# A change to a kernel

A Trainium2 kernel in raw Bass. Each change is traced through the code before it is run; then its result is given, and at the end why.

## The inputs

From the reference program:

~~~python
D_MODEL = 1024
BATCH = 1
SEQ = 512
DEPTH = 2
N_MIXERS = 2
POOL_WINDOWS = (2, 4, 8, 16)
N_POOL_GROUPS = len(POOL_WINDOWS)
POOL_GROUP_DIM = D_MODEL // N_POOL_GROUPS
HEAD_DIM = 64
N_HEADS = D_MODEL // HEAD_DIM
DIL_CONFIGS = ((128, 1), (512, 4), (2048, 16))
N_DIL_GROUPS = len(DIL_CONFIGS)
ATTN_WIDTH = N_HEADS * HEAD_DIM
QKV_WIDTH = N_DIL_GROUPS * 3 * ATTN_WIDTH
D_FF = 2816
MACARON_WEIGHT = 0.5
ALPHA = (2.0 * DEPTH) ** 0.25
BETA = (8.0 * DEPTH) ** -0.25
LN_EPS = 1e-5
MASK_VALUE = -1e30
N_A = DEPTH // 2
N_B = DEPTH - N_A
N_META = 16
A_EXPAND = 128
A_HEADS = D_MODEL // A_EXPAND
A_DV = D_MODEL // A_HEADS
A_CHUNK = 64
B_HEADS = 16
B_HDIM = D_MODEL // B_HEADS
Q_BLOCK = 128
FG_BIAS_INIT = 2.0
D_FF_2 = ((8 * D_MODEL // 3 + 63) // 64) * 64
CONV_W = 3
EPS = 1e-6
_drawn_inputs = setup_inputs
def setup_inputs(seed=0):
    out = dict(first_inputs(seed))
    for name, value in second_inputs(seed + 1).items():
        if name != "x":
            out[name + "_2"] = value
    return out
def setup_inputs(seed=0):
    import zlib
    import numpy as np
    out = dict(_drawn_inputs(seed))
    spreads = {}
    factors = {}
    for name, (base, spread) in spreads.items():
        noise = np.random.default_rng([zlib.crc32(name.encode()), seed]).standard_normal(out[name].shape)
        drawn = base * np.exp(spread * noise) if base else spread * noise
        out[name] = jnp.asarray(drawn.astype(out[name].dtype))
    for name, factor in factors.items():
        out[name] = (out[name] * factor).astype(out[name].dtype)
    return out
~~~

## The kernel

This version passes the check below. Parts that the changes do not touch are left out, as marked.

~~~python
from contextlib import ExitStack
import numpy as np
import concourse.bass as bass
from concourse import mybir
F32 = mybir.dt.float32
F32R = mybir.dt.float32r
ACT = mybir.ActivationFunctionType
ALU = mybir.AluOpType
AX_X = mybir.AxisListType.X
P = 128
D = 1024
KD = D // P
# ... lines 13 to 35 left out
NI = S // R4
# ... lines 37 to 75 left out
def constants():
# ... lines 77 to 85 left out
    steps = np.abs(i - np.arange(NI)[None, :])
    n = 3 * HEADS
    slopes = 2.0 ** (-8.0 * np.arange(1, n + 1) / n)
    near = np.where(steps <= DIL[1][0], -4.0 * steps, MASKED)
    same = np.where(steps % 4 == 0, -4.0 * steps, MASKED)
# ... lines 91 to 106 left out
def plan():
# ... lines 108 to 133 left out
    def add(kind, counts={}, **more):
        lead = stages[-1].get("lead", 0) if stages else 0
        held = [st["halved"] for st in stages if "halved" in st][-1:] or [0]
        stages.append(dict(kind=kind, led=max(0, lead - AHEAD), held=held[0], **at, **more))
        for key, n in counts.items():
            at[key + "0"] += n
    def down(kind, units, chunks, lead, **more):
        halved = LATE[len(chunks)]
        sums = dict(q=1 + 2 * (KD + halved), p=KD + halved) if kind == "project" else \
            dict(j=1 + KD + halved, w=KD + halved)
        add(kind, dict(u=units, t=KD, z=halved, e=halved * len(chunks), **sums, **more.pop("counts")),
            chunks=chunks, halved=halved, lead=lead, **more)
    def project(source, src0, chunks, coef, l, j, lead, early=0):
# ... lines 147 to 161 left out
    ffn1(0, 0, lead=4)
# ... lines 163 to 165 left out
    ffn1(0, 2, lead=4)
    ffn1(1, 0, lead=4)
    add("attend1", dict(u=9 * KD, t=9 * KD))
    project("att", 0, (KD,), 1.0, 1, 1, lead=4, early=RING)
    ffn1(1, 2, lead=4)
    outs = ("norm00",)
    add("renorm", inputs(*outs), outs=outs, tok=T, lead=4)
# ... lines 173 to 257 left out
def build(nc, wstream, xT, metaT, params, consts, out):
    with ExitStack() as ctx:
# ... lines 260 to 461 left out
        def beside(st, k, tile=None, split=None):
            two = (3, 6) if st["kind"] == "project2" else (2, 5)
# ... lines 464 to 479 left out
        def square_buffer(st, h, k):
            c = half_cols(st["tok"], h)
            if st["kind"] == "renorm":
# ... lines 483 to 490 left out
        def follower(st):
            return STAGES[STAGES.index(st) + 1]
# ... lines 493 to 548 left out
        def input_of(st):
            return y_f if follower(st)["kind"] == "glu2" else mix
# ... lines 551 to 601 left out
        def _(pe):
# ... lines 603 to 623 left out
            def first_units(st, count, tok):
# ... lines 625 to 631 left out
                if st["kind"] == "hgrn":
# ... lines 633 to 637 left out
                ahead = (KD // 2 if st["kind"] == "glu2" else 0) if between else KD
# ... lines 639 to 680 left out
            def pack(st, i, up):
# ... lines 682 to 700 left out
                elif up:
# ... lines 702 to 809 left out
                    pe.wait_ge(s_in, in0 + k + 1)
                    for a, c0, cols in halves(st["tok"]):
                        m = products(early_bank(st, n) + a, (st["u0"] + n) % RING, k, src, st.get("src0", 0) + k, c0, cols,
                                     k == 0, k == KD - 1)
                if ks[-1] == KD - 1:
                    m.then_inc(s_unit, 1)
            def begin_high(st, n, ks):
                (hi, _), _, in0 = out_source(st)
                if ks[0] == 0:
                    pe.wait_ge(s_lo, st["u0"] + n + 1)
                for k in ks:
                    pe.wait_ge(s_hhi, in0 + k + 1)
                    for a, c0, cols in halves(st["tok"]):
                        for w in (w_hi, w_lo):
                            pe.matmul(ps[:, early_bank(st, n) + a, 0:cols], w[:, (st["u0"] + n) % RING, k, :],
                                      hi[:, k, c0:c0 + cols], start=k == 0 and w is w_hi, stop=False)
            def begin_low(st, n, ks):
                (_, lo), s_in, in0 = out_source(st)
                for k in ks:
                    pe.wait_ge(s_in, in0 + k + 1)
                    for a, c0, cols in halves(st["tok"]):
                        pe.matmul(ps[:, early_bank(st, n) + a, 0:cols], w_hi[:, (st["u0"] + n) % RING, k, :],
                                  lo[:, k, c0:c0 + cols], start=False, stop=False)
            def project(st):
                chunks, tok, halved = st["chunks"], st["tok"], st["halved"]
                src, s_in, in0 = out_source(st)
                full = KD - halved
                steps = squared = 0
                square_steps = (17, 19, 21) if halved == 1 else range(18, 18 + KD)
                for n in range(st["early"] if src != (att_hi, att_lo) else 0):
                    begin(st, n, range(KD - 1, KD))
                free = ()
                if before(st)["kind"] == "glu":
                    b, m = quad_of(before(st), KF // 2 - 1), pack_of(before(st), KF // 2 - 1, 1)
                    free = ((M["silu"], 3 * b + 2), (M["add"], 3 * m - 2), (M["add"], 3 * m + 3))
                for n in range(st["early"], full):
                    pe.wait_ge(s_evac, st["t0"] + min(n - RING + 1 + (st["early"] > 0 and tok == S), full))
                    if n < len(free):
                        pe.wait_ge(*free[n])
                    k0 = 0
                    for c, kn in enumerate(chunks):
                        u = st["u0"] + len(chunks) * n + c
                        unit(u, u % RING, n % RING, tok, src, k0 + st.get("src0", 0), kn, c == 0, c == len(chunks) - 1,
                             ready=(s_in, in0 + k0 + 1) if n == 0 else None)
                        k0 += kn
                for h in range(2):
                    c0, width = half_of(tok, h)
                    for n in range(full, KD):
                        if h == 0:
                            pe.wait_ge(s_evac, st["t0"] + min(n - RING + 1 + (st["early"] > 0 and tok == S), full))
                        k0 = 0
                        for c, kn in enumerate(chunks):
                            u = st["u0"] + len(chunks) * n + c
                            if h == 0:
                                pe.wait_ge(s_lo, u + 1)
                            for k in range(kn):
                                m = products(2 * (n % RING) + h, u % RING, k, src, st.get("src0", 0) + k0 + k,
                                             c0, width, k0 + k == 0, k0 + k == sum(chunks) - 1)
                                if k == kn - 1:
                                    m.then_inc(s_unit if h else s_ua, 1)
# ... lines 870 to 875 stand in the diff
                            k0 += kn
                if st.get("outs"):
                    squares_of(st, 0, range(squared, KD))
# ... lines 879 to 884 stand in the diff
                    between.append(lambda: squares_of(st, 1, range(KD)))
            def sums_of(st, h):
                full = KD - st["halved"]
                if st["kind"] == "project":
                    if not st["n0"]:
                        pe.wait_ge(s_init, 5 * 16)
                    for q in range(2):
                        pe.wait_ge(s_sum, st["q0"] + 2 * full + 2 * st["halved"] * (h + 1) + q)
                        pe.matmul(ps[:, 2 + h if q else mean_bank(st, h), 0:S // 2], mean_w[:, :],
                                  sums[:, q, half_cols(S, h)], start=True, stop=True).then_inc(s_stat, 1)
                else:
                    if st["halved"] == 1:
                        pe.wait_ge(s_evac, st["t0"] + 6)
                    elif h == 0:
                        pe.wait_ge(s_za, st["z0"] + 2)
                    else:
                        pe.wait_ge(s_evac, st["t0"] + 6)
                    pe.wait_ge(s_sum2, st["j0"] + 1 + full + st["halved"] * (h + 1))
                    pe.matmul(ps[:, h, 0:st["tok"] // 2], mean_w[:, :], sums[:, 1, half_cols(st["tok"], h)],
                              start=True, stop=True)\
                        .then_inc(s_rst, 1)
            def squares_of(st, h, tiles):
                for k in tiles:
                    pe.wait_ge(s_sqr, st["s0"] + KD * h + k + 1)
# ... lines 909 to 915 stand in the diff
                for n in range(RING, KD):
                    u, t = st["u0"] + n, st["t0"] + n
                    pe.wait_ge(s_evac, t - RING + 1)
                    unit(u, u % RING, n % RING, S, x_src, 0, KD)
            def pool_group(st):
                for v in range(2):
                    u = st["u0"] + v
                    pe.wait_ge(s_lo, u + 1)
                    for w in range(KD):
                        n, k = 4 * v + w // 2, 4 * v + 2 * (w // 4) + w % 2
                        t = st["t0"] + n
                        if k % 2 == 0:
                            pe.wait_ge(s_evac, t - RING + 1)
                        pe.wait_ge(s_hlo, st["h0"] - KD + k + 1)
                        m = products(2 * (n % RING), u % RING, w, h_src, k, META, S, k % 2 == 0, k % 2 == 1)
                        if w % 2 and w < KD - 1:
                            m.then_inc(s_group, 1)
                    m.then_inc(s_unit, 1)
            def attend1(st):
                def head(half):
                    return slice(HD * half, HD * half + HD)
                def turn_values(p, g):
                    v = 3 * p + g
                    pe.wait_ge(s_evac, st["t0"] + 9 * p + 7 + g)
                    if v >= 1:
                        pe.wait_ge(A["val"], v)
                    if p >= 1:
                        pe.wait_ge(A["att"], p)
                    for i in range(R4):
                        m = pe.transpose(ps[:, 6 + g % 2, i * P:(i + 1) * P], vT[:, v % 2, i * P:(i + 1) * P],
                                         ident[:, :])
                    m.then_inc(A["vtr"], 1)
                def scores(p, plane):
                    if plane == 0:
                        pe.wait_ge(s_evac, st["t0"] + 9 * p + 6)
                    if plane < 2 and p >= 1:
                        pe.wait_ge(A["x"], 4 * p)
                    if plane >= 2:
                        pe.wait_ge(A["add"], 8 * p + 2 * plane - 2)
                    buf = p % 2
                    if plane < 2:
                        for r in range(R4):
                            for half in range(2):
                                q, k = (qk[head(half), buf, 2 * plane + 2 + x, r * P:(r + 1) * P] for x in (0, 1))
                                m = pe.matmul(ps[:, score_bank(plane, half), r * P:(r + 1) * P], k, q,
                                              start=True, stop=True)
                    else:
                        for b in (plane - 2, plane):
                            lo, hi = window(b)
                            for half in range(2):
                                m = pe.matmul(by_query(ps[:, score_bank(plane, half), :])[:, :, lo // R4:hi // R4],
                                              qk[head(half), buf, 1, P * b:P * b + P],
                                              by_query(qk[head(half), buf, 0, :])[:, :, lo // R4:hi // R4],
                                              start=True, stop=True)
                    m.then_inc(A["score"], 1)
                def turn_maxima(p):
                    for half in range(2):
                        pe.wait_ge(A["max"], 6 * p + 5 + half)
                        for r in range(R4):
                            m = pe.transpose(ps[:, 2 + half, r * P:(r + 1) * P], over_keys[:, half, r * P:(r + 1) * P],
# ... lines 976 to 1046 left out
                nxt = follower(st)
# ... lines 1048 to 1061 left out
            def hgrn(st):
# ... lines 1063 to 1105 left out
                def mean_square(n, slot=2):
                    pe.wait_ge(G["sq"], n + 1)
                    for a, c0, w in halves(T):
                        m = pe.matmul(ps[:, 2 * slot + a, 0:w], mean_w[:, :], pair[:, 0, c0:c0 + w],
                                      start=True, stop=True)
                    m.then_inc(G["ms"], 1)
                def step(n, odd, before, before2):
# ... lines 1113 to 1115 left out
                    for j in range(0 if not start else 4, 4):
# ... lines 1117 to 1119 left out
                        if j == 0 and before2:
                            mean_square(n - 2)
# ... lines 1122 to 1132 left out
                nxt = follower(st)
                pe.wait_ge(s_evac, nxt["t0"] - 1)
                begin(nxt, 0, range(0, 3))
                mean_square(KD - 2)
# ... lines 1137 to 1147 left out
                mean_square(KD - 1, 3)
# ... lines 1149 to 1178 left out
            def fox(st):
# ... lines 1180 to 1214 left out
                def weigh(p, part, blocks, heads=(0, 1)):
# ... lines 1216 to 1220 left out
                    elif p == KD - 2:
# ... lines 1222 to 1270 left out
                nxt = follower(st)
# ... lines 1272 to 1281 left out
            run = dict(glu=glu, project=project, pool_in=pool_in, pool_group=pool_group,
                       attend1=attend1, glu2=glu_conv, project2=project, renorm=renorm, hgrn=hgrn,
                       fox_values=fox_values, fox=fox)
            for st in STAGES:
                if st["kind"] in run:
                    run[st["kind"]](st)
        @block.scalar
        def _(act):
# ... lines 1290 to 1318 left out
            def glu(st):
# ... lines 1320 to 1322 left out
                def high(i, up, step):
# ... lines 1324 to 1334 left out
                    elif step == 3:
# ... lines 1336 to 1340 left out
                    elif step == 3:
# ... lines 1342 to 1446 left out
                    packs(i)
                packs(last, (0,))
                last_pack()
                act.wait_ge(s_unit, st["u0"] + 4 * (last + 1))
                for i in range(3, last + 1):
                    convert(i)
            open_half = []
            def project(st):
                chunks, full, m = st["chunks"], KD - st["halved"], st["halved"]
                def square(k, h, before):
                    act.wait_ge(s_sum, st["q0"] + 1 + 2 * before)
                    c = slice(META, T) if h is None else half_cols(S, h)
                    act.activation(pair[:, 0, c], res[:, k, c], ACT.Square).then_inc(s_sq, 1)
                def mean_square(h):
                    act.wait_ge(s_stat, 4 * st["n0"] + 2 * h + 1)
                    act.activation(pair[:, 1, half_cols(S, h)], ps[:, mean_bank(st, h), 0:S // 2], ACT.Square)\
                        .then_inc(s_var, 1)
                def root(h):
                    v, r = 10 * st["n0"] + 5 * h, rstd[:, half_cols(S, h)]
                    act.wait_ge(s_var, v + 3)
                    act.activation(r, r, ACT.Ln).then_inc(s_var, 1)
                    act.wait_ge(s_var, v + 4)
                    act.activation(r, r, ACT.Exp, scale=-0.5).then_inc(s_var, 1)
                def affine(h, k):
                    n = 2 * KD * st["n0"] + KD * h + k + 1
                    r = res[:, k, half_cols(S, h)]
                    bias = par_of(f"ln_bias{st['l']}{st['j']}", k)
                    act.wait_ge(s_nrm, n)
                    if not st["scaled"]:
                        act.activation(r, r, ACT.Identity, bias=bias).then_inc(s_aff, 1)
                    else:
                        act.activation(x_hi[:, k, half_cols(S, h)], r, ACT.Identity, bias=bias).then_inc(s_xhi, 1)
                def add_bias(h, *ks):
                    for k in ks if st["scaled"] else ():
                        r = res[:, k, half_cols(S, h)]
                        act.wait_ge(s_xhi, st["x0"] + KD * h + k + 1)
                        act.activation(r, r, ACT.Identity, bias=par_of(f"ln_bias{st['l']}{st['j']}", k)).then_inc(s_bias, 1)
                def late_tile(q):
                    act.wait_ge(s_evac, st["t0"] + full + q + 1)
                    square(full + q, 1, full + m + q)
                if not st["n0"]:
                    act.wait_ge(s_res, KD)
                    act.wait_ge(s_eps, 1)
                load_log_exp()
                for k in range(full):
                    for c in range(len(chunks)):
                        split_ahead(st, k, len(chunks), c, ahead_of(st))
                    act.wait_ge(s_evac, st["t0"] + k + 1)
                    square(k, None, k)
                for u in own_units(st):
                    split(u, u % RING)
                for q in range(m):
                    act.wait_ge(s_za, st["z0"] + q + 1)
                    square(full + q, 0, full + q)
                nxt = st["u0"] + len(chunks) * KD
                def lead(j):
                    if j < st["lead"]:
                        split(nxt + j, (nxt + j) % RING)
                mean_square(0)
# ... lines 1506 to 1524 stand in the diff
                    for k in range(3):
                        affine(0, k)
                    lead(2)
                    affine(0, 3)
                    lead(3)
                    affine(0, 4)
                    add_bias(0, 0, 1)
                    affine(0, 5)
                    add_bias(0, 2)
                    affine(0, 6)
                    add_bias(0, 3)
                    affine(0, 7)
                    late_tile(0)
                    add_bias(0, 4, 5)
                else:
                    lead(0)
                    affine(0, 0)
                    lead(1)
                    for k in range(1, 4):
                        affine(0, k)
                    late_tile(0)
                    lead(2)
                    lead(3)
                    affine(0, 4)
                    add_bias(0, 0, 1)
                    affine(0, 5)
                    add_bias(0, 2)
                    affine(0, 6)
                    add_bias(0, 3)
                    affine(0, 7)
                    late_tile(1)
                    add_bias(0, 4)
                    for q in range(2, m):
                        late_tile(q)
                    add_bias(0, 5)
                mean_square(1)
                add_bias(0, 6, 7)
                root(1)
                if follower(st)["kind"] == "glu":
                    load_silu()
                for k in range(KD):
                    affine(1, k)
                    add_bias(1, k)
            def pool_in(st):
                for n in range(KD):
                    act.wait_ge(s_unit, st["u0"] + n + 1)
                    if n < 2:
                        act.wait_ge(s_pad, 1)
                    else:
                        act.wait_ge(s_win, win_steps(n - 1))
                    act.activation(upad[:, n % 2, LEFT:LEFT + S], psv(n % RING), ACT.Copy)\
                        .then_inc(s_evac, 1)
                    if n < KD - AHEAD:
                        split(st["u0"] + n + RING, (st["u0"] + n) % RING)
                    if n >= 1:
                        high_mixed(n - 1)
                high_mixed(KD - 1)
            def high_mixed(n):
                act.wait_ge(s_win, win_steps(n + 1))
# ... lines 1584 to 1597 left out
            def attend1(st):
# ... lines 1599 to 1646 left out
                nxt = follower(st)["u0"]
# ... lines 1648 to 1652 left out
            def glu2(st):
# ... lines 1654 to 1691 left out
                def high(i, step):
# ... lines 1693 to 1700 left out
                    elif step in (0, 3):
# ... lines 1702 to 1706 left out
                    elif step == 3:
# ... lines 1708 to 1865 left out
                def lead(j):
                    if j < st["lead"]:
                        split(nxt + j, (nxt + j) % RING)
# ... lines 1869 to 1872 left out
                    squares((0,))
                    lead(1)
                    squares((1, 2, 3))
                    late_tile(0)
                    squares(range(4, KD))
                    lead(2)
                else:
                    late_tile(0)
                    lead(0)
                    squares((0, 1, 2, 3))
                    late_tile(1)
                    lead(1)
                    squares((4, 5, 6, 7))
                    late_tile(2)
                    lead(2)
                roots(tok, (0, s_sqp, st["s0"] + KD, 2, s_root2, 4 * st["i0"]))
                if m == 1:
                    roots(tok, other)
                    for k in range(KD):
                        high(st, 0, k)
                else:
                    for k in range(4):
                        high(st, 0, k)
                    lead(3)
                    for k in range(4, KD):
                        high(st, 0, k)
                    late_tile(3)
                    roots(tok, other)
                for k in range(KD):
                    square(st, 1, k)
                roots(tok, (1, s_sqp, st["s0"] + 2 * KD, 3, s_root2, 4 * st["i0"] + 2))
                for k in range(KD):
                    high(st, 1, k)
            def roots(tok, *which):
                for h, s_ms, ready, bank, s_step, done in which:
                    act.wait_ge(s_ms, ready)
                    act.activation(rstd[:, half_cols(tok, h)], ps[:, bank, 0:tok // 2], ACT.Ln, bias=eps[:, 0:1])\
                        .then_inc(s_step, 1)
                for h, _, _, _, s_step, done in which:
                    r = rstd[:, half_cols(tok, h)]
                    act.wait_ge(s_step, done + 1)
                    act.activation(r, r, ACT.Exp, scale=-0.5).then_inc(s_step, 1)
            def square(st, h, k):
                if h == 0 and k in added_on_vector(st):
                    act.wait_ge(s_addv, k - added_on_vector(st)[0] + 1)
                else:
                    act.wait_ge(s_add, st["a0"] + KD * h + k + 1)
                squared(st, h, k)
            def renormed(st, h, k):
                act.wait_ge(s_aff, KD * h + k + 1)
                squared(st, h, k)
            def squared(st, h, k):
                past(act, s_sqp, st["s0"] + KD * h + (k + 1 - SQUARES if k >= SQUARES else 0))
                act.activation(square_buffer(st, h, k), res[:, k, half_cols(st["tok"], h)], ACT.Square)\
                    .then_inc(s_sqr, 1)
            def high(st, h, k):
                act.wait_ge(s_y, st["y0"] + KD * h + k + 1)
                c = half_cols(st["tok"], h)
                act.activation(x_hi[:, k, c], input_of(st)[:, k, c], ACT.Copy).then_inc(s_xhi, 1)
# ... lines 1932 to 1938 stand in the diff
                split(nxt + 2, (nxt + 2) % RING)
# ... lines 1940 to 1945 stand in the diff
                    second_half(k)
                roots(st["tok"], (1, s_sqp, st["s0"] + 2 * KD, 3, s_root2, 4 * st["i0"] + 2))
                for k in range(KD):
                    high(st, 1, k)
            def hgrn(st):
                def products(n, odd):
                    out = (
                        lambda p: (past(act, G["qin"], n), act.activation(sbv(g_q, T), p, ACT.Copy)),
                        lambda p: (past(act, G["c"], n), act.activation(sbv(g_b, T), p, ACT.Sigmoid)),
                        lambda p: (past(act, G["turn"], n), act.activation(sbv(g_v, T), p, ACT.Copy)),
                        lambda p: (past(act, G["og"], 2 * n - 2 if not isinstance(n, int) or n > 1 else 0),
                                   act.activation(sbv(g_gate[:, odd, :], T), p, ACT.Silu)),
                    )
                    return out
                def take(n, odd, j):
                    if not (at_start(n) and j <= AHEAD):
                        split(st["u0"] + 4 * n + j + AHEAD, (st["u0"] + j + AHEAD) % RING)
                    act.wait_ge(s_unit, st["u0"] + 4 * n + j + 1)
                    p = psv(j if isinstance(n, int) and n == 0 else j % 2, T)
                    products(n, odd)[j](p)[1].then_inc(s_evac, 1)
                    if at_start(n) and j == 0:
                        split(st["u0"] + RING, st["u0"] % RING)
                def decays(n):
                    act.wait_ge(G["k"], n + 1)
                    act.activation(g_b[:, :], g_b[:, :], ACT.Ln).then_inc(G["ln"], 1)
                    act.wait_ge(G["c"], n + 1)
                    past(act, G["state"], NCH * n)
                    act.activation(g_eb[:, :], g_c[:, :], ACT.Exp).then_inc(G["eb"], 1)
                    past(act, G["score"], n)
                    act.activation(g_kin[:, :], g_c[:, :], ACT.Exp, scale=-1.0).then_inc(G["enb"], 1)
                    act.wait_ge(G["d"], n + 1)
                    act.activation(g_kout[:, :], g_kout[:, :], ACT.Exp).then_inc(G["ed"], 1)
                def copies(n):
                    act.wait_ge(G["turn"], n + 1)
                    act.activation(g_kt[:, :, :], ps[:, 4, :].rearrange("p (b n) -> p b n", n=P), ACT.Copy)\
                        .then_inc(G["kt"], 1)
                    past(act, G["o"], n)
                    act.activation(g_vt[:, :, :], ps[:, 5, :].rearrange("p (b n) -> p b n", n=P), ACT.Copy)\
                        .then_inc(G["vt"], 1)
                def squares(n):
                    act.wait_ge(G["oe"], 2 * n + 2)
                    past(act, G["ms"], n)
                    act.activation(pair[:, 0, :], g_o[:, :], ACT.Square).then_inc(G["sq"], 1)
                def root(n):
                    act.wait_ge(G["eps"], n + 1)
                    act.activation(g_rs[:, :], g_rs[:, :], ACT.Ln).then_inc(G["lnr"], 1)
                    act.wait_ge(G["lnr"], n + 1)
                    act.activation(g_rs[:, :], g_rs[:, :], ACT.Exp, scale=-0.5).then_inc(G["rs"], 1)
                def high(n):
                    act.wait_ge(G["og"], 2 * n + 2)
                    act.activation(h_hi[:, bass.ds(n, 1), :].rearrange("p a t -> p (a t)"), g_o[:, :], ACT.Copy)\
                        .then_inc(s_hhi, 1)
                def step(n, odd, before, before2):
                    if before:
                        load_log_exp()
                        decays(n - 1)
                    take(n, odd, 0)
                    if before2:
                        root(n - 2)
# ... lines 2005 to 2019 left out
                nxt = follower(st)["u0"]
# ... lines 2021 to 2023 left out
                root(KD - 2)
# ... lines 2025 to 2028 left out
                root(KD - 1)
# ... lines 2030 to 2125 left out
            run = dict(load=load, glu=glu, project=project, pool_in=pool_in,
                       pool_group=pool_group, attend1=attend1, glu2=glu2, project2=project2,
                       renorm=renorm, hgrn=hgrn, fox_values=fox_values, fox=fox)
            for st in STAGES:
                if st["kind"] in run:
                    run[st["kind"]](st)
        @block.vector
        def _(dve):
# ... lines 2134 to 2159 left out
            def glu(st):
# ... lines 2161 to 2163 left out
                def combine(c):
                    t, b = 4 * st["r0"], before(st)
                    x = [res[:, k0:k0 + KH, tokens(h)] for k0 in (0, KH) for h in range(2)]
                    if c == 0:
                        if b["kind"] == "load":
# ... lines 2169 to 2172 left out
                    elif c == 1:
# ... lines 2174 to 2213 left out
                def low(i, up, step):
# ... lines 2215 to 2220 left out
                    elif step == 3:
# ... lines 2222 to 2354 left out
            open_half = []
            def project(st):
# ... lines 2357 to 2380 left out
                    dve.tensor_tensor(sums[:, 1, c], sums[:, 1, c], pair[:, 0, c], ALU.add).then_inc(s_sum, 1)
                def late_tile(q):
                    dve.wait_ge(s_unit, st["u0"] + len(chunks) * (full + q + 1))
                    take(full + q, 1, full + m + q, s_evac, st["t0"] + full + q + 1)
                def variance(h):
                    v, r = 10 * st["n0"] + 5 * h, rstd[:, half_cols(S, h)]
                    dve.wait_ge(s_var, v + 1)
                    dve.wait_ge(s_stat, 4 * st["n0"] + 2 * h + 2)
                    dve.tensor_tensor(r, ps[:, 2 + h, 0:S // 2], pair[:, 1, half_cols(S, h)], ALU.subtract)\
                        .then_inc(s_var, 1)
                    dve.wait_ge(s_var, v + 2)
                    dve.tensor_scalar(r, r, 0.0, LN_EPS, ALU.max, ALU.add).then_inc(s_var, 1)
                gain = f"ln_gain{st['l']}{st['j']}"
                def centre(h, k):
                    c = half_cols(S, h)
                    dve.tensor_tensor(res[:, k, c], res[:, k, c], ps[:, mean_bank(st, h), 0:S // 2], ALU.subtract)\
                        .then_inc(s_cen, 1)
                def normalise(h, k):
                    n, c = 2 * KD * st["n0"] + KD * h + k + 1, half_cols(S, h)
                    if k == 0:
                        dve.wait_ge(s_var, 10 * st["n0"] + 5 * h + 5)
                    dve.wait_ge(s_cen, n)
                    dve.scalar_tensor_tensor(out=res[:, k, c], in0=res[:, k, c], scalar=par_of(gain, k),
                                             in1=rstd[:, c], op0=ALU.mult, op1=ALU.mult).then_inc(s_nrm, 1)
                def low(h, k):
                    c = half_cols(S, h)
                    dve.wait_ge(s_bias, st["b0"] + KD * h + k + 1)
                    dve.tensor_tensor(x_lo[:, k, c], res[:, k, c], x_hi[:, k, c].bitcast(F32), ALU.subtract)\
                        .then_inc(s_xlo, 1)
                def whole_tile(k):
                    dve.wait_ge(s_unit, st["u0"] + len(chunks) * (k + 1))
                    take(k, None, k, s_evac, st["t0"] + k + 1)
                if st["early"]:
                    whole_tile(0)
                    for k in range(full):
                        if k + 1 < full:
                            whole_tile(k + 1)
                        split_ahead(st, k, 1, 0, ahead_of(st))
                        summed(k, slice(META, T), k, s_evac, st["t0"] + k + 1)
                else:
                    for k in range(full):
                        for c in range(len(chunks)):
                            split_ahead(st, k, len(chunks), c, ahead_of(st))
                        whole_tile(k)
                for u in own_units(st):
                    split(u, u % RING)
                for q in range(m):
                    dve.wait_ge(s_ua, st["e0"] + len(chunks) * (q + 1))
                    take(full + q, 0, full + q, s_za, st["z0"] + q + 1)
                nxt = st["u0"] + len(chunks) * KD
                def lead(j):
                    if j < st["lead"]:
                        split(nxt + j, (nxt + j) % RING)
                def pairs(h, ks):
                    for k in ks:
                        centre(h, k)
                        normalise(h, k)
                variance(0)
                for k in range(4):
                    centre(0, k)
# ... lines 2441 to 2455 stand in the diff
                                centre(1, k + 2)
                    open_half.append(second_half)
                    return
                if m == 1:
                    lead(1)
                    lead(2)
                    pairs(0, (4,))
                    lead(3)
                    pairs(0, range(5, KD))
                    late_tile(0)
                else:
                    lead(0)
                    lead(1)
                    late_tile(0)
                    lead(2)
                    pairs(0, (4, 5))
                    lead(3)
                    pairs(0, range(6, KD))
                    for q in range(1, m):
                        late_tile(q)
                for k in range(KD // 2):
                    low(0, k)
                variance(1)
                for k in range(KD // 2, KD):
                    low(0, k)
                centre(1, 0)
                centre(1, 1)
                for k in range(KD + 1):
                    if k < KD:
                        normalise(1, k)
                    if k + 2 < KD:
                        centre(1, k + 2)
                    if k:
                        low(1, k - 1)
            def pool_in(st):
                def mixed(n):
                    g = n // 2
                    w = POOL_WINDOWS[g]
                    h = w // 2
                    dve.wait_ge(s_evac, st["t0"] + n + 1)
                    u, done = upad[:, n % 2, :], 3 * n
                    if n >= 2:
                        dve.wait_ge(s_win, done - 3)
                    if w == 2:
                        dve.tensor_tensor(win[:, n % 2, 0:S], u[:, LEFT - 1:LEFT - 1 + S], u[:, LEFT:LEFT + S], ALU.add)\
                            .then_inc(s_win, 1)
                    else:
                        steps = S + h - 1
                        dve.tensor_tensor_scan(win[:, n % 2, 0:steps], u[:, LEFT:LEFT + steps],
                                               u[:, LEFT - w:LEFT - w + steps], 0.0, ALU.add, ALU.subtract)\
                            .then_inc(s_win, 1)
                    at_ = 0 if w == 2 else h - 1
                    x = win[:, n % 2, at_:at_ + S]
                    ends = x.rearrange("p (a e) -> p a e", e=EDGE)[:, ::S // EDGE - 1, :]
                    dve.wait_ge(s_win, done + 1)
                    dve.tensor_tensor(ends, ends, edge[:, g, :, :], ALU.mult).then_inc(s_win, 1)
                    dve.wait_ge(s_win, done + 2)
                    dve.scalar_tensor_tensor(out=pair[:, n % 2, META:T], in0=x, scalar=1.0 / w,
                                             in1=u[:, LEFT:LEFT + S], op0=ALU.mult, op1=ALU.subtract).then_inc(s_win, 1)
# ... lines 2515 to 2533 left out
            def attend1(st):
# ... lines 2535 to 2641 left out
                nxt = follower(st)["u0"]
# ... lines 2643 to 2648 left out
            def glu2(st):
# ... lines 2650 to 2658 left out
                def combine(c):
# ... lines 2660 to 2665 left out
                    elif c == 1:
# ... lines 2667 to 2719 left out
                def low(i, step):
# ... lines 2721 to 2724 left out
                    elif step in (0, 3):
# ... lines 2726 to 2732 left out
                    elif step == 3:
# ... lines 2734 to 2847 left out
            def project2(st):
# ... lines 2849 to 2862 left out
                    dve.scalar_tensor_tensor(out=mix[:, k, c], in0=mix[:, k, c], scalar=par_of(st["after"], k),
                                             in1=rstd[:, c], op0=ALU.mult, op1=ALU.mult).then_inc(s_mx, 1)
# ... lines 2865 to 2890 left out
                def lead(j):
                    if j < st["lead"]:
                        split(nxt + j, (nxt + j) % RING)
                def second_half():
# ... lines 2895 to 2916 left out
                if m == 1:
                    second_half()
                    lows(st, 0, range(KD))
                else:
# ... lines 2921 to 2924 left out
                    second_half()
# ... lines 2926 to 2943 left out
            def renorm(st):
                inputs(st, 0)
                nxt = follower(st)["u0"]
                for u in (nxt + 2, nxt + 3):
                    split(u, u % RING)
                open_half[0]()
# ... lines 2950 to 2952 left out
            def hgrn(st):
# ... lines 2954 to 3062 left out
                nxt = follower(st)["u0"]
# ... lines 3064 to 3230 left out
            run = dict(load=load, glu=glu, project=project, pool_in=pool_in,
                       pool_group=pool_group, attend1=attend1, glu2=glu2, project2=project2,
                       renorm=renorm, hgrn=hgrn, fox_values=fox_values, fox=fox)
            for st in STAGES:
                if st["kind"] in run:
                    run[st["kind"]](st)
        @block.gpsimd
        def _(pool):
            def scale_residual(st):
                b = before(st)
                if st["kind"] == "glu":
                    pool.wait_ge(M["t"], 4 * st["r0"] + 4)
                    pool.wait_ge(M["mul"], 3 * quad_of(st, 5))
                if b["kind"] == "load":
# ... lines 3245 to 3261 left out
            for n, st in enumerate(STAGES):
                if st["kind"] == "project":
                    pool.wait_ge(s_stat, 4 * st["n0"] + 4)
                if st["kind"] == "project2":
                    add_mixed(st)
                if st["kind"] == "pool_in":
# ... lines 3268 to 3271 left out
                if st["kind"] == "renorm":
                    pool.dma_start(g_chunk[:, :], consts[:, C_CHUNK:C_CHUNK + T]).then_inc(G["tab"], 16)
                    pool.dma_start(g_keep[:, 0, :], consts[:, C_KEEP:C_KEEP + S]).then_inc(G["tab"], 16)
                if st["kind"] == "fox_values":
                    pool.wait_ge(s_xlo, st["x0"])
                    pool.dma_start(f_mask[:, :], consts[:, C_CAUSAL:C_CAUSAL + P]).then_inc(FX["tab"], 16)
                if st["kind"] == "glu2" and not st["c0"]:
                    pool.memset(upad2[:, :, 0:2], 0.0).then_inc(s_zero, 1)
                if st["kind"] == "attend1":
                    pool.dma_start(bias[:, :, :], consts[:, C_BIAS:C_BIAS + N_BIAS].rearrange("p (a n) -> p a n", a=4)).then_inc(s_tab, 16)
                if n and (before(st)["kind"] == "load" or before(st).get("scaled")):
# ... lines 3283 to 3317 left out
def kernel(**inputs):
# ... lines 3319 to 3322 left out
    args = [nc.dram_tensor(k, a.shape, F32, kind="ExternalInput").ap() for k, a in arrays.items()]
    out = nc.dram_tensor("out", (D, S), F32, kind="ExternalOutput").ap()
# ... lines 3325 to 3327 left out
~~~

## The check

Each version is built for the chip and then run in the instruction-level simulator with its race detector on. The run must end, and the outputs must be finite and agree with the reference within bounds. A version can fail by a data race, a semaphore race, a deadlock, NaN or inf, wrong values, a read of memory that it has not written, or a refusal by the build. The simulator fills memory that was never written with NaN and refuses most reads of bytes that still belong to an earlier tile. The race detector takes semaphore waits and drains, with what follows from them, as order. Queue order serves between TensorE's matmuls and transposes, except in the row-tile case below; on another engine it does not order a compute instruction's write after an earlier compute instruction's read, whatever the distance. It also counts as data races, when nothing orders them, two engines on one PSUM bank and 32-partition quadrant, reads included; two matmuls from different row tiles of one tiling mode into one bank and quadrant; and two Pool instructions in which different Q7 cores both read or both write the same 16 partitions, the cores being counted from each operand's start partition. A wait on an engine's compute instruction covers its earlier compute instructions. Most reads of SBUF or PSUM bytes last written under another tensor's name are refused, padding included.

## Change 1, to the kernel above

~~~diff
--- before.py
+++ after.py
@@ -870,6 +870,8 @@
                                 steps += h
                                 if h and steps == 5:
                                     sums_of(st, 0)
+                                if h and follower(st)["kind"] == "renorm" and steps in (15, 17, 19, 21):
+                                    squares_of(follower(st), 0, [steps // 2 - 7])
                                 if h and st.get("outs") and steps in square_steps:
                                     squares_of(st, 0, [squared])
                                     squared += 1
@@ -879,6 +881,9 @@
                 if st.get("scaled") or st.get("outs") and halved > 1:
                     at1 = (3, 0) if st["kind"] == "project2" else (3, 6) if halved == 1 else (3, 7)
                     late.append(lambda j, k: sums_of(st, 1) if (j, k) == at1 else None)
+                elif follower(st)["kind"] == "renorm":
+                    squares_of(follower(st), 0, range(4, KD))
+                    sums_of(st, 1)
                 else:
                     sums_of(st, 1)
                 if st.get("outs"):
@@ -909,7 +914,6 @@
                     pe.matmul(ps[:, 2 + h, 0:st["tok"] // 2], mean_w[:, :], square_buffer(st, h, k),
                               start=k == 0, stop=k == KD - 1).then_inc(s_sqp, 1)
             def renorm(st):
-                squares_of(st, 0, range(KD))
                 between.append(lambda: squares_of(st, 1, range(KD)))
             def pool_in(st):
                 first_units(st, RING, S)
@@ -1506,19 +1510,18 @@
                 root(0)
                 if not st["scaled"]:
                     nxt_st = follower(st)
-                    for k in range(4):
+                    lead(1)
+                    for k in range(KD):
                         affine(0, k)
                         renormed(nxt_st, 0, k)
                     late_tile(0)
-                    lead(1)
-                    for k in range(4, KD):
-                        affine(0, k)
-                        renormed(nxt_st, 0, k)
-                    mean_square(1)
                     def second_half(k):
                         affine(1, k)
                         renormed(nxt_st, 1, k)
-                    open_half.extend((lambda: root(1), second_half))
+                    def end_of_first():
+                        mean_square(1)
+                        root(1)
+                    open_half.extend((end_of_first, second_half))
                     return
                 if m == 1:
                     lead(1)
@@ -1932,7 +1935,6 @@
             def renorm(st):
                 root_of_layer, second_half = open_half
                 roots(st["tok"], (0, s_sqp, st["s0"] + KD, 2, s_root2, 4 * st["i0"]))
-                root_of_layer()
                 nxt = follower(st)["u0"]
                 for k in range(4):
                     high(st, 0, k)
@@ -1940,6 +1942,7 @@
                 for k in range(4, KD):
                     high(st, 0, k)
                 split(nxt + 3, (nxt + 3) % RING)
+                root_of_layer()
                 act.wait_ge(G["lb"], 3)
                 act.activation(g_lb[:, 0:2, :], g_lb[:, 0:2, :], ACT.Exp).then_inc(G["lb"], 1)
                 for k in range(KD):
@@ -2441,15 +2444,14 @@
                 for k in range(4):
                     normalise(0, k)
                 if not st["scaled"]:
-                    pairs(0, (4, 5))
+                    pairs(0, (4, 5, 6, 7))
                     late_tile(0)
-                    pairs(0, (6, 7))
                     lead(1)
                     bounds_begin()
-                    variance(1)
-                    centre(1, 0)
-                    centre(1, 1)
                     def second_half():
+                        variance(1)
+                        centre(1, 0)
+                        centre(1, 1)
                         for k in range(KD):
                             normalise(1, k)
                             if k + 2 < KD:
~~~

### Trace

1. The hunks, in order.
- PE `project`, steps: with follower kind `renorm`, `squares_of(follower(st), 0, [steps // 2 - 7])` at h = 1, steps 15, 17, 19, 21. Touches bank 2, `s_sqr`, `s_sqp`.
- PE `project`, end: tiles 4..7 of those squares, then `sums_of(st, 1)`.
- PE `renorm`: the first-half squares leave; the second half stays in `between`.
- ACT `project`: `lead(1)` first, eight affine/square pairs, `late_tile(0)`; `mean_square(1)` moves into `end_of_first`.
- ACT `renorm`: `root_of_layer()` goes after the highs and `split(nxt + 3)`.
- DVE `project`: pairs 4..7 precede `late_tile(0)`; `variance(1)` and two centres move into `second_half`.

2. Are all eight square tiles issued exactly once? D_FF / 128 = 22 products per tile. ACT and DVE call only `late_tile(0)` in this path, so `halved` is 1, full = 7, and the h = 1 pass covers tile 7 with steps 1..22. `steps // 2 - 7` gives 0, 1, 2, 3. The tail gives 4..7. `s_sqp` rises by eight in order, with start at 0 and stop at 7. `roots` still waits `s0 + KD`. The count closes.

3. Does the early square matmul overwrite a live bank 2? `sums_of(st, 0)` at step 5 writes ps bank 2, and `variance(0)` on DVE reads it. Square 0 waits `s_sqr >= s0 + 1`. That comes from ACT `squared`, after the `s_aff` wait, after `affine(0, 0)`, which waits `s_nrm`; `normalise(0, 0)` waits `s_var` 10·n0+5, which needs `variance(0)`. The read is ordered by semaphores. Tile 7 accumulates in slot 7 % 4 = 3 if RING is 4 (units `nxt + 2`, `nxt + 3` in the code agree with a four-slot ring), banks 6 and 7. The Trainium skill's PSUM page limits the flag clearing to the written bank and quadrants, so tile 7's open sum survives.

4. Does PE stall on ACT while ACT stalls on PE? ACT's `lead(1)` replaces unit nxt-3. With 22 products in three chunks, that is tile 7's first chunk, released at its last h = 1 product; a chunk of at most KD = 8 ends by step 8, before the first new wait at 15. The scaled m == 1 path has `lead(1)` at the same place. Then `squared(k)` waits, for k >= SQUARES, on `s_sqp` s0+k+1-SQUARES. PE's square k needs only ACT square k, so the ring advances for any positive SQUARES. SQUARES is left out but does not decide this.

5. Does DVE's moved late tile close a cycle? DVE normalises tiles 0..7 without a wait on the end of tile 7. Its `late_tile(0)` waits `s_unit` u0 + 8·len(chunks), incremented at step 22, before the tail squares. PE at 15..21 needs squares 0..3 from ACT, fed by normalise 0..3. The tail squares need normalise 4..7, which now precede the late tile. ACT's `late_tile(0)` waits `s_evac` from DVE, with all first-half squares already issued. `sums_of(st, 1)` then waits the late sum. No cycle.

6. Do the columns overlap? Renorm has tok = T = 528, so its half is 264 wide. `square` uses `slice(META, T)` for S tokens, so the S halves are read as 16..272 and 272..528, and the T halves as 0..264 and 264..528. The late tile writes `res[:, 7]` from 272; the first-half squares end at 264. `affine(0, k)` covers 16..272. Who writes the META columns is left out, but tile 0 was already squared before the late tile. `roots` for h = 0 writes `rstd` below 264, after all eight squares and hence after all half-0 normalise reads. The layer's half 1 starts at 272, so its later `variance(1)` meets no write from that root.

7. Is the deferred second half complete and ordered? ACT `mean_square(1)` waits `s_stat` 4·n0+3, then increments `s_var` to v+1. DVE `variance(1)` waits that and `s_stat` 4·n0+4. DVE's `inputs(st, 0)` and the two splits come first, while ACT issues roots, highs and splits and then `end_of_first`; none of the printed ones needs half 1. `root(1)` waits v+3 and v+4, and DVE's normalise waits 10·n0+10. `s_cen` and `s_nrm` keep their orders. `pair[:, 1, 272:528]` is written later, with its reader after it.

8. Does bank 3 live long enough? It now holds half-1 statistics until `variance(1)` in renorm. `squares_of(st, 1)` writes it only after `s_sqr` from `renormed(nxt_st, 1, 0)`, which follows `affine(1, 0)` and so variance(1). The mean bank was already read by `centre(1, k + 2)` in the old `second_half`, so its lifetime already reached there. The follower's `first_units` runs around `between`; its bank choice is in omitted lines. Bank 3 was already reserved there for the second-half squares.

9. Are square buffers safe when tiles 4..7 come before the late tile? `square_buffer` for renorm is left out. Reuse is guarded by `past(act, s_sqp, ...)`. An alias with tile 7's operands for k >= 4 alone cannot be checked; a ring of at most four slots repeats buffers already written before the late tile in the old order.

10. Does `follower(st)` exist for each new call? `follower` indexes STAGES + 1. PE `project` tests `project2`, so it probably serves that kind as well, and the new test is evaluated at h = 1 for every such stage. If the final stage went through it with nothing after, Python would raise an index error at build. The end of `plan` is left out; this stays a residual risk.

11. Do the gpsimd loads get ahead? Pool waits `s_stat` 4·n0+4 before the renorm loads. That increment now comes after the first-half squares too, so the loads start no earlier relative to PE. `bounds_begin()` still precedes `second_half`, and ACT's `G["lb"]` wait follows `root_of_layer()`. DVE reaches `bounds_begin()` without needing that root, so the wait is met.

12. Weighing: no printed line shows a fault. The riskiest new access is the square matmul into bank 2 during tile 7, closed by `pe.wait_ge(s_sqr, st["s0"] + KD * h + k + 1)` and the chain in step 3. What remains is the unseen last-stage follower and the unseen buffers. The forecast is a pass.

Verdict before the run: it passes the check (chance of passing: 77 in 100).

### Result

The version passed the check. It also gave the right result on a Trainium2 chip.

## Why change 1 passed

A near version deadlocked:

~~~text
DeadlockException: Deadlock detected!
simulate(): machine quiescent with 58 timeline(s) still parked — deadlock:
  core 0 I-21273: parked on SemWait { wait: SyncWait { sync_type: semaphore, id: 126, ant_name: Some("s_var"), wait_mode: sem_ge_imm, wait_value: Some(58), wait_reg: None }, receive_overhead_ns: 8 }
  core 0 I-27554: parked on SemWait { wait: SyncWait { sync_type: semaphore, id: 114, ant_name: Some("s_hi"), wait_mode: sem_ge_imm, wait_value: Some(373), wait_reg: None }, receive_overhead_ns: 11 }
[cut]
~~~

From that version to this one:

~~~diff
--- before.py
+++ after.py
@@ -1936,5 +1936,4 @@
                 root_of_layer, second_half = open_half
                 roots(st["tok"], (0, s_sqp, st["s0"] + KD, 2, s_root2, 4 * st["i0"]))
-                root_of_layer()
                 nxt = follower(st)["u0"]
                 for k in range(4):
@@ -1944,4 +1943,5 @@
                     high(st, 0, k)
                 split(nxt + 3, (nxt + 3) % RING)
+                root_of_layer()
                 act.wait_ge(G["lb"], 3)
                 act.activation(g_lb[:, 0:2, :], g_lb[:, 0:2, :], ACT.Exp).then_inc(G["lb"], 1)
~~~

The easiest place to break is the order of ACT's `renorm`. The change defers `variance(1)` on DVE into `second_half`, which DVE's `renorm` reaches through `open_half[0]()` only after `split(u, u % RING)` for `nxt + 2` and `nxt + 3`. ACT's `root(1)` waits `s_var` at `v + 3`, which only `variance(1)` gives. ACT must therefore supply its own part of those two splits first. `root_of_layer()` placed after `split(nxt + 3, (nxt + 3) % RING)` does that.

The near version called `root_of_layer()` straight after `roots(...)`. Its message shows a wait for `s_var` 58 (I-21273): with n0 = 5, v = 10·5 + 5 = 55 and v + 3 = 58, so this is ACT in `root(1)`. The `s_hi` wait at 373 (I-27554) is likely DVE's `split` of `nxt + 2`, waiting for the high half that ACT writes later in the same stage; the body of `split` and the engines are not printed. ACT waited for DVE's variance and DVE for ACT's split. The rule comes from code and message: each engine runs its own program in order, so crossed waits never clear. The older kernel could call the root early because DVE ran `variance(1)` in `project`, before those splits.

The trace in hindsight. The forecast was right. Step 7 came nearest: it lists ACT's "roots, highs and splits and then `end_of_first`" against DVE's splits, but never says that DVE's splits need ACT's, so the real cycle is only half closed; step 12 named bank 2 as the riskiest place instead. Steps 4 (RING, SQUARES), 6 (`half_cols`, META writers), 8 (`first_units` banks) and 9 (`square_buffer`) rested on left-out lines or a guess. Step 10's doubt was partly closable: ACT's `project` already calls `follower(st)` for scaled and unscaled stages alike. The pass settles the remaining index doubt, and for this build the buffer and bank doubts under the race detector; the chip run gave the right result.

To carry over. When a change defers one engine's producing step into a later stage, list what that engine must wait for before reaching it, and check that the consuming engine issues its own part of that before its own wait on the deferred result.
